# A change to a kernel

A Trainium2 kernel in raw Bass. Each change is traced through the code before it is run; then its result is given, and at the end why.

## The inputs

From the reference program:

~~~python
D_MODEL = 1024
BATCH = 1
SEQ = 256
DEPTH = 2
ATTN_WIDTH = D_MODEL // 2
RNN_WIDTH = D_MODEL - ATTN_WIDTH
DIFF_HEAD_DIM = 64
N_DIFF_HEADS = ATTN_WIDTH // (2 * DIFF_HEAD_DIM)
V_HEAD_DIM = 2 * DIFF_HEAD_DIM
ROT_DIM = DIFF_HEAD_DIM // 4
ROPE_THETA = 500000.0
LRU_BLOCK = 64
N_LRU_BLOCKS = RNN_WIDTH // LRU_BLOCK
CONV_WIDTH = 4
LRU_C = 8.0
D_FF = 4 * D_MODEL
PLE_DIM = 256
Q_BLOCK = 128
EPS = 1e-6
IN_WIDTH = 3 * ATTN_WIDTH + 2 * RNN_WIDTH
DEPTH_2 = 4
N_MIXERS = 3
N_A = (DEPTH_2 + 2) // 3
N_B = (DEPTH_2 + 1) // 3
N_C = DEPTH_2 // 3
N_HEADS = 16
HEAD_DIM = D_MODEL // N_HEADS
D_FF_2 = ((8 * D_MODEL // 3 + 127) // 128) * 128
ROT_DIM_2 = HEAD_DIM // 4
NEG = -1e30
MOBA_BLOCK = 256
MOBA_TOPK = 3
MOBA_Q_CHUNK = 32
MLA_Q_RANK = 384
MLA_KV_RANK = 256
MLA_NOPE = 64
MLA_ROPE = 32
MLA_V = 64
MLA_IN = MLA_Q_RANK + MLA_KV_RANK + MLA_ROPE
_drawn_inputs = setup_inputs
def setup_inputs(seed=0):
    out = dict(first_inputs(seed))
    for name, value in second_inputs(seed + 1).items():
        if name != "x":
            out[name + "_2"] = value
    return out
def setup_inputs(seed=0):
    import zlib
    import numpy as np
    out = dict(_drawn_inputs(seed))
    spreads = {}
    factors = {'lam_q': 3.231,
     'b_gate_a': 8.0,
     'b_gate_x': 8.0,
     'g_ple': 6.744,
     'norm_ffn1_2': 4.065,
     'norm_ffn2_2': 4.866,
     'mla_q_norm_2': 8.0,
     'mla_kv_norm_2': 8.0,
     'final_norm_2': 2.783}
    for name, (base, spread) in spreads.items():
        noise = np.random.default_rng([zlib.crc32(name.encode()), seed]).standard_normal(out[name].shape)
        drawn = base * np.exp(spread * noise) if base else spread * noise
        out[name] = __import__('jax').numpy.asarray(drawn.astype(out[name].dtype))
    for name, factor in factors.items():
        out[name] = (out[name] * factor).astype(out[name].dtype)
    return out
~~~

## The kernel

This version passes the check below. Parts that the changes do not touch are left out, as marked.

~~~python
import math
from contextlib import ExitStack
import numpy as np
import concourse.bass as bass
from concourse import mybir
P = 128
SEQ, D = 256, 1024
TT = SEQ // P
# ... lines 9 to 14 stand in the diff
PAIRS_A = D_FF_A // SEQ
PAIRS_B = D_FF_B // SEQ
HEADS, HD = 16, 64
# ... lines 18 to 21 left out
EPS = 1e-6
# ... lines 23 to 26 left out
CHUNKS_MIX_A, CHUNKS_PLE = 14, 5
CHUNKS_MLP, CHUNKS_FFN = 2 * PAIRS_A, 3 * PAIRS_B
CHUNKS_MIX_B = {"stick": 16, "moba": 16, "mla": 12}
N_CHUNKS = (DEPTH_A * (CHUNKS_MIX_A + CHUNKS_MLP + CHUNKS_PLE)
            + DEPTH_B * 2 * CHUNKS_FFN + sum(CHUNKS_MIX_B[m] for m in MIXERS))
# ... lines 32 to 41 stand in the diff
        self.known, self.take = known, take
        self.sems, self.count, self.marks = {}, {}, {}
# ... lines 44 to 48 left out
    def sig(self, name, key, by=1):
        sem = self.sem(name)
        self.count[name] += by
        assert (name, key) not in self.marks, (name, key)
        self.marks[name, key] = self.count[name]
        return sem, by
    def when(self, name, key):
        return self.sem(name), 1 if self.known is None else self.known[name, key]
# ... lines 57 to 69 left out
def write(nc, known, stream, x, pT, positions, gains, gains_T, lam_qk, lru_cols, gates, consts, out):
# ... lines 71 to 74 left out
    with ctx:
        def sb(name, shape, dt=f32):
            return ctx.enter_context(nc.sbuf_tensor(name, shape, dt))
        S = Signals(known, lambda name: ctx.enter_context(nc.semaphore(name)))
        sig, when = S.sig, S.when
        raw = sb("raw", [P, RAW, CH])
        w_hi = sb("w_hi", [P, SPLIT, CH], f32r)
        w_lo = sb("w_lo", [P, SPLIT, CH], f32r)
        h = sb("h", [P, TT, D])
        xn = sb("xn", [P, TT, D])
        xT = sb("xT", [P, KT, 2, SEQ], f32r)
        cat = sb("cat", [P, KT, 2, SEQ], f32r)
        big = sb("big", [P, 10256])
        gain = sb("gain", [P, D])
        gain_T = sb("gain_T", [P, N_NORMS + 1, KT])
        rb_diag = sb("rb_diag", [P, 2 * SEQ])
        rb, diag = rb_diag[:, 0:SEQ], rb_diag[:, SEQ:2 * SEQ]
        cst = sb("cst", [P, C_END])
        ropeA = sb("ropeA", [P, 2, SEQ])
        small = sb("small", [P, 256])
        lru_par = sb("lru_par", [P, DEPTH_A, L_END])
        bfc = sb("bfc", [P, 4, P], bf16)
        acc = ctx.enter_context(nc.psum_tensor("acc", [P, 4, 512], f32))
        tb = ctx.enter_context(nc.psum_tensor("tb", [P, 4, 512], f32))
# ... lines 99 to 101 left out
        def cut(at, *shape):
            n = int(np.prod(shape))
            v = big[:, at:at + n]
            if len(shape) == 2:
                return v.rearrange("p (a b) -> p a b", a=shape[0])
            if len(shape) == 3:
                return v.rearrange("p (a b c) -> p a b c", a=shape[0], b=shape[1])
            return v
# ... lines 110 to 132 left out
        ss, ms, rms, r0, r1, r2, rstd = [small[:, 2 * i:2 * i + 2] for i in range(7)]
        mx, nmx, sm, rs = [small[:, 16 + 32 * i:48 + 32 * i].rearrange("p (m t) -> p m t", t=2) for i in range(4)]
        lam = small[:, 144:146]
        sp8, sp8n = small[:, 146:154], small[:, 154:162]
        t8a, t8b = small[:, 162:170], small[:, 170:178]
        s8 = [small[:, 178 + 8 * i:186 + 8 * i] for i in range(6)]
        cf = small[:, 226:228]
        first_rstd, ss2 = small[:, 238:240], small[:, 240:242]
        row_scale = small[:, 236:238]
        dots = small[:, 228:232]
        dexp = small[:, 232:236]
        def split_hi(act, c, j=0, i=0):
            k = c + j
            if isinstance(i, int) and k + RAW * i >= N_CHUNKS:
                return
            act.wait_ge(raw_full[k % RAW], 16 * (k // RAW + 1) + 16 * i)
            if k >= SPLIT:
                act.wait_ge(chunk_used, k - SPLIT + 1 + RAW * i)
            act.activation(w_hi[:, k % SPLIT, :], raw[:, k % RAW, :], ACT.Copy).then_inc(hi_done, 1)
        def split_lo(dve, c, j=0, i=0):
            k = c + j
            if isinstance(i, int) and k + RAW * i >= N_CHUNKS:
                return
# ... lines 156 to 161 stand in the diff
            pool.tensor_tensor(w_lo[:, k % SPLIT, :], raw[:, k % RAW, :], w_hi[:, k % SPLIT, :],
                               ALU.subtract).then_inc(lo_done, 1)
        def used(eng, k, i=0):
# ... lines 165 to 171 stand in the diff
                order.sort(key=lambda step: step[1])
            for f, kt in order:
                at = kt * width + f * m
                hi, lo = w_hi[:, s, at:at + m], w_lo[:, s, at:at + m]
# ... lines 176 to 184 left out
                yield
        def columns(pe, *args, **kw):
# ... lines 187 to 199 stand in the diff
                    between[step]()
                a_hi = src(kt)[:, 0, t * P:(t + 1) * P]
                a_lo = src(kt)[:, 1, t * P:(t + 1) * P]
                if before_last is not None and (t, nn, kt) == (TT - 1, n - 1, 0):
# ... lines 204 to 210 left out
                if acc_done is not None and kt == kts - 1 and (t, nn) != (1, 1):
                    last.then_inc(*sig("acc_done", (acc_done, t, nn)))
# ... lines 213 to 219 left out
        def h_ready(eng, n, t, half):
            eng.wait_ge(*when("h_new", (n, t, half)))
# ... lines 222 to 231 left out
        def flip_lower(pe, n):
            def before_last():
                h_ready(pe, following(n), 1, 0)
                for t in range(TT):
                    flip(pe, following(n), t, 0)
            return before_last if n + 1 != N_NORMS - 1 else None
        def norm_pe(pe, n, last_kind):
            if last_kind is None:
                for t in range(TT):
                    flip(pe, n, t, 0)
            if last_kind == "ple":
                h_ready(pe, n, 1, 1)
# ... lines 244 to 256 stand in the diff
                h_ready(act, n, t, 1)
                to = xn[:, t, :] if n != BRIDGE + 1 else cut(4096 + D * t, D)
                act.activation(to, h[:, t, :], ACT.Square, accum_out=ss[:, t:t + 1]).then_inc(*sig("sumsq", (n, t)))
            if n == BRIDGE + 1:
                for t in range(TT):
                    act.wait_ge(*when("gained", t))
                    act.activation(cut(4096 + D * (2 + t), D), xn[:, t, :], ACT.Square,
                                   accum_out=ss2[:, t:t + 1]).then_inc(*sig("sumsq", (BRIDGE, t)))
                act.wait_ge(*when("meansq", BRIDGE))
                act.activation(rms, ms, ACT.Sqrt).then_inc(*sig("root", BRIDGE))
            act.wait_ge(*when("meansq", n))
            act.activation(rms, ms, ACT.Sqrt).then_inc(*sig("root", n))
        def spread_act(act, n, kind):
            if kind not in ("mlp", "ple", "end"):
                act.wait_ge(*when("spread", n))
                act.activation(rb, acc[:, 3, 0:SEQ] if kind == "ffn" else tb[:, 3, 0:SEQ], ACT.Copy).then_inc(*sig("rb", n))
        def spread(pe, n, to=tb[:, 3, 0:SEQ]):
            pe.wait_ge(*when("diag", n))
            pe.matmul(to, every, diag, start=True, stop=True).then_inc(*sig("spread", n))
        def newton(dve, root, mean, a, b, out_, key):
            dve.wait_ge(*when("root", key))
            dve.reciprocal(a, root).then_inc(*sig("own", (key, "rc")))
            dve.wait_ge(*when("own", (key, "rc")))
            dve.tensor_tensor(b, a, a, ALU.mult).then_inc(*sig("own", (key, "sq")))
            dve.wait_ge(*when("own", (key, "sq")))
            dve.tensor_tensor(b, b, mean, ALU.mult).then_inc(*sig("own", (key, "xm")))
            dve.wait_ge(*when("own", (key, "xm")))
            dve.tensor_scalar(b, b, -0.5, 1.5, ALU.mult, ALU.add).then_inc(*sig("own", (key, "nt")))
            dve.wait_ge(*when("own", (key, "nt")))
            dve.tensor_tensor(out_, b, a, ALU.mult).then_inc(*sig("own", (key, "rstd")))
            dve.wait_ge(*when("own", (key, "rstd")))
        def x_low(dve, n, b):
            dve.wait_ge(*when("x_hi", (n, b)))
            for kt in (2 * b, 2 * b + 1):
                last = dve.scalar_tensor_tensor(xT[:, kt, 1, :], tb[:, b, (kt % 2) * SEQ:(kt % 2 + 1) * SEQ],
                                                gain_T[:, n, kt:kt + 1], xT[:, kt, 0, :], ALU.mult, ALU.subtract)
            last.then_inc(*sig("x_lo", (n, b)))
        def norm_dve(dve, n, last_kind):
            for b in range(0 if last_kind is None else 1, 4):
                x_low(dve, n, b)
        def factor_dve(dve, n, kind):
            if n == BRIDGE + 1:
                for t in range(TT):
                    dve.wait_ge(*when("sumsq", (n, t)))
                dve.tensor_scalar(ms, ss, 1.0 / D, EPS, ALU.mult, ALU.add).then_inc(*sig("meansq", BRIDGE))
                newton(dve, rms, ms, r0, r1, first_rstd, BRIDGE)
                dve.tensor_tensor(r2, first_rstd, first_rstd, ALU.mult).then_inc(*sig("own", "bridge0"))
                for t in range(TT):
                    dve.wait_ge(*when("sumsq", (BRIDGE, t)))
                dve.wait_ge(*when("own", "bridge0"))
                dve.tensor_tensor(ss2, ss2, r2, ALU.mult).then_inc(*sig("own", "bridge1"))
                dve.wait_ge(*when("own", "bridge1"))
                dve.tensor_scalar(ms, ss2, 1.0 / D, EPS, ALU.mult, ALU.add).then_inc(*sig("meansq", n))
                newton(dve, rms, ms, r0, r1, rstd, n)
                dve.tensor_tensor(rstd, rstd, first_rstd, ALU.mult).then_inc(*sig("own", "bridge2"))
                dve.wait_ge(*when("own", "bridge2"))
            else:
                for t in range(TT):
                    dve.wait_ge(*when("sumsq", (n, t)))
                dve.tensor_scalar(ms, ss, 1.0 / D, EPS, ALU.mult, ALU.add).then_inc(*sig("meansq", n))
                newton(dve, rms, ms, r0, r1, rstd, n)
            if kind == "mlp":
                dve.tensor_tensor(row_scale, rstd, rstd, ALU.mult).then_inc(*sig("own", (n, "scale")))
                dve.wait_ge(*when("own", (n, "scale")))
            if kind == "ffn":
                dve.tensor_scalar(row_scale, rstd, 0.5, None, ALU.mult).then_inc(*sig("own", (n, "scale")))
                dve.wait_ge(*when("own", (n, "scale")))
            if kind == "ple":
# ... lines 325 to 339 stand in the diff
            a = dst.shape[1]
            return dve.tensor_tensor(dst, src, rb.unsqueeze(1).to_broadcast([P, a, SEQ]), ALU.mult)
        def x_ready(pe, n):
# ... lines 343 to 348 stand in the diff
        def residual(dve, n, c_last, scale=None):
            for nn in range(2):
                for t in range(TT):
                    if (t, nn) == (1, 1):
                        if n + 1 != N_NORMS - 1:
                            x_low(dve, n + 1, 0)
                        used(dve, c_last)
                    else:
                        dve.wait_ge(*when("acc_done", (c_last, t, nn)))
                    hv = h[:, t, nn * 512:(nn + 1) * 512]
                    dve.scalar_tensor_tensor(hv, acc[:, 2 * t + nn, :], 1.0 if scale is None else scale[:, t:t + 1], hv,
                                             ALU.mult, ALU.add).then_inc(*sig("h_new", (n + 1, t, nn)))
        def repeat(eng, turns, last_phase, body, at=0):
            apart = 1 if last_phase else 0
            with eng.Fori(at, turns - apart) as i:
# ... lines 364 to 372 stand in the diff
            order = [(f, kt) for f in range(2) for kt in range(KT)]
            if after is not None:
# ... lines 375 to 446 left out
        def ffn_pe(pe, f, c, n):
# ... lines 448 to 452 left out
            def turn(i, first=False):
                for j in range(2):
# ... lines 455 to 464 left out
                    down(pe, c + 4 + 3 * j, j, i, first=first and j == 0)
# ... lines 466 to 472 stand in the diff
                used(act, c + j, i)
                if k:
                    act.wait_ge(hid_p, bg + k + 2 * i)
                act.activation(two(f_bg), up_part(k or None, 0, 1), ACT.Copy).then_inc(hid_b, 1)
# ... lines 477 to 479 left out
            def low_up(k, j, i=0):
# ... lines 481 to 483 left out
                act.activation(two(f_bu), up_part(k, 1, 1), ACT.Copy).then_inc(hid_b, 1)
            def hidden(k, i=0):
                act.wait_ge(hid_t, base + 1 + k + 2 * i)
                act.activation(hid[:, k % 2, :, 0, :], two(f_hid), ACT.Copy).then_inc(hid_hi, 1)
# ... lines 488 to 504 left out
        def ffn_dve(dve, f, c, n):
# ... lines 506 to 539 left out
            def turn(i):
                for j in range(2):
# ... lines 542 to 546 left out
                    split_lo(dve, c, 3 + 3 * j + SPLIT, i)
                    hidden_lo(j + 1, i)
                    if j == 0 or not (isinstance(i, int) and i == LAST_TURN):
# ... lines 550 to 556 stand in the diff
            if kind in ("mlp", "ffn"):
                HT[kind, l], BG[kind, l], BB[kind, l] = at
                at[0] += PAIRS_A if kind == "mlp" else PAIRS_B
                at[1] += 0 if kind == "mlp" else PAIRS_B
                at[2] += PAIRS_A if kind == "mlp" else 2 * PAIRS_B
        def ple_pe(pe, l, c, n):
            for j in range(4):
                pe.wait_ge(*when("x_lo", (n, j)))
                rows(pe, c + j, acc_tn, lambda kt: xT[:, 2 * j + kt, :, :], 2, 2, j == 0, j == 3,
                     view=wide, acc_done=("gate", c) if j == 3 else None,
                     before_last=(lambda: flip(pe, n, 1, 1)) if j == 0 else None)
            pe.wait_ge(*when("p_lo", l))
            rows(pe, c + 4, lambda t, nn: tb[:, 2 * nn + t, :], lambda kt: cat[:, 6 + kt, :, :], 2, 2, True, True, view=wide,
                 acc_done=c + 4, before_last=flip_lower(pe, n))
        def ple_act(act, l, c, n):
            act.wait_ge(*when("p_in", l))
            act.activation(cat[:, 6:8, 0, :], p_in, ACT.Copy).then_inc(*sig("p_hi", l))
# ... lines 574 to 576 left out
            for nn in range(2):
                for t in range(TT):
# ... lines 579 to 582 left out
                    act.activation(xn[:, t, nn * 512:(nn + 1) * 512], acc[:, 2 * t + nn, :], ACT.Sigmoid,
                                   scale=rstd[:, t:t + 1]).then_inc(*sig("gate", (l, t, nn)))
# ... lines 585 to 598 left out
                    dve.tensor_tensor(g, tb[:, 2 * nn + t, :], g, ALU.mult).then_inc(*sig("own", ("ple", l, t, nn)))
                    dve.wait_ge(*when("own", ("ple", l, t, nn)))
                    dve.tensor_tensor(hv, hv, g, ALU.add).then_inc(*sig("h_new", (following(n), t, nn)))
# ... lines 602 to 653 left out
            def add(t, nn):
                hv = h[:, t, nn * 512:(nn + 1) * 512]
                dve.tensor_tensor(hv, acc_tn(t, nn), hv, ALU.add).then_inc(*sig("h_new", (n + 1, t, nn)))
# ... lines 657 to 683 left out
        PLAN = {"moba": plan(True, 24, 6), "stick": plan(False, 22, 6)}
# ... lines 685 to 713 left out
            def product(self, e, u, after=None):
                pe, i = self.pe, self.i
                if u == 0:
                    if e >= 3:
                        fed_taken(pe, self.kind, i, e - 3 if e < 5 else e - 2)
                    if e % 3 == 2:
                        self.at = self.v_by_steps(e)
                    else:
                        o = fed_bank(e)
                        self.at = columns_by_steps(pe, self.c + e, lambda f: o[:, f * SEQ:(f + 1) * SEQ],
                                                   2, KT, SEQ, after=after)
                next(self.at, None)
                if u == UNITS - 1:
                    next(self.at, None)
# ... lines 728 to 775 left out
            dve.tensor_tensor(b, b, cos, ALU.mult).then_inc(*sig("own", ("turn", i, e)))
# ... lines 777 to 889 left out
                    dve.tensor_reduce(mx[:, pair, 1], tb[:, 0:2, P:CAUSAL], AX.X, ALU.max).then_inc(*sig("own", ("mx", i, p)))
# ... lines 891 to 1009 left out
                    dve.tensor_scalar(L, z_banks(p), 0.0, None, ALU.max).then_inc(*sig("own", ("l", i, p)))
# ... lines 1011 to 1015 left out
                    dve.scalar_tensor_tensor(L, L, scale, e, ALU.mult, ALU.add).then_inc(*sig("own", ("m", i, p)))
# ... lines 1017 to 1252 left out
                dve.tensor_tensor(raw_ss, tb[:, k, 0:2], rstd2, ALU.mult).then_inc(*sig("own", ("lat_ss", i, k)))
# ... lines 1254 to 1256 left out
                dve.tensor_tensor(rk, s8[5][:, two_], rstd, ALU.mult).then_inc(*sig("own", ("lat_rk", i, k)))
# ... lines 1258 to 1265 left out
            dve.tensor_tensor(rstd2, rstd, rstd, ALU.mult).then_inc(*sig("own", ("rstd2", i)))
# ... lines 1267 to 1298 left out
        X0, X1, G0, Q0, K0, G1, Q1, K1, V0, V1, Y0, Y1, O0, O1 = range(CHUNKS_MIX_A)
# ... lines 1300 to 1313 left out
        def mix_a_pe(pe, l, c, n):
            def product(j, between={}, after=None):
                o = A_BANK[j]
                for u, _ in enumerate(columns_by_steps(pe, c + j, lambda f: o[:, f * SEQ:(f + 1) * SEQ], 2, KT, SEQ, after=after)):
                    if u in between:
                        between[u]()
# ... lines 1320 to 1361 left out
            def out_rows(j, between={}, **kw):
                at_ = 2 * ((j - Y0 + 2) % 4)
# ... lines 1364 to 1371 stand in the diff
            pe.wait_ge(*when("conv", (l, 3)))
            pe.wait_ge(*when("gates_in", l))
# ... lines 1374 to 1417 left out
        def mix_a_act(act, l, c, n):
# ... lines 1419 to 1422 left out
            def exps(hd):
# ... lines 1424 to 1426 left out
                for u in range(2):
                    m, dst = 2 * hd + u, probs[:, 2 * (hd % 2) + u, :]
                    act.activation(dst[:, 0:P], tb[:, u, 0:P], ACT.Exp, bias=nmx[:, m, 0:1], scale=HD ** -0.5,
                                   accum_out=sm[:, m, 0:1])
                    last = act.activation(dst[:, P:CAUSAL], tb[:, u, P:CAUSAL], ACT.Exp, bias=nmx[:, m, 1:2],
                                          scale=HD ** -0.5, accum_out=sm[:, m, 1:2])
                last.then_inc(*sig("exps", ("a", l, hd)))
            def flip_copy(hd):
# ... lines 1435 to 1437 left out
                act.activation(att_T[:, 0:CAUSAL], tb[:, 2, 0:CAUSAL], ACT.Copy).then_inc(*sig("flip_out", ("a", l, hd)))
            def values(j):
                used(act, c + j)
                g = j - V0
                for t in range(TT):
                    last = act.activation(a_v[:, t, g * SEQ:(g + 1) * SEQ], A_BANK[j][:, t * SEQ:(t + 1) * SEQ], ACT.Copy,
                                          scale=rstd[:, t:t + 1])
                last.then_inc(*sig("v_out", ("a", l, g)))
            def squares(hd):
                act.wait_ge(*when("o_out", (l, hd)))
                for t in range(TT):
                    last = act.activation(a_dump[:, 2 * hd + t, :], a_o[:, t, hd * P:(hd + 1) * P], ACT.Square,
                                          accum_out=s8[2][:, 2 * hd + t:2 * hd + t + 1])
                last.then_inc(*sig("o_sq", (l, hd)))
            def root(g):
                act.wait_ge(*when("o_ms", (l, g)))
                act.activation(s8[1][:, 4 * g:4 * g + 4], s8[0][:, 4 * g:4 * g + 4], ACT.Sqrt)\
                   .then_inc(*sig("root", ("a", l, g)))
            def cat_high(g):
# ... lines 1457 to 1465 stand in the diff
            raw_copy(K0)
            split_hi(act, c, K0 + SPLIT)
# ... lines 1468 to 1471 left out
            act.wait_ge(*when("gates", (l, 1)))
            for t in range(4):
                last = act.activation(a_i[:, t, :], i_bank(t), ACT.Sigmoid, bias=par[:, L_BX + t:L_BX + t + 1])
            last.then_inc(*sig("gate_sig", l))
            act.wait_ge(*when("own_act", ("r", l, 3)))
            for t in range(4):
                act.activation(a_a[:, t, :], a_r[:, t, :], ACT.Exp, scale=sp8n[:, 4 * l + t:4 * l + t + 1])
                last = act.activation(a_th[:, t, :], a_r[:, t, :], ACT.Tanh, scale=sp8[:, 4 * l + t:4 * l + t + 1])
            last.then_inc(*sig("own_act", ("th", l)))
            act.wait_ge(*when("own_act", ("th", l)))
            act.activation(a_r[:, :, :], a_a[:, :, :], ACT.Square).then_inc(*sig("decay", l))
# ... lines 1483 to 1485 left out
            act.activation(a_th[:, :, :], a_th[:, :, :], ACT.Sqrt).then_inc(*sig("lru_root", l))
            raw_copy(Q1)
            act.wait_ge(*when("a_taken", (l, G0)))
# ... lines 1489 to 1518 left out
        def mix_a_dve(dve, l, c, n):
# ... lines 1520 to 1531 left out
            def conv(t):
                dve.wait_ge(*when("a_taken", (l, X0 if t < 2 else X1)))
                for k_ in range(4):
                    src = a_x[:, t, k_:k_ + SEQ]
                    w = par[:, L_CONV + 4 * k_ + t:L_CONV + 4 * k_ + t + 1]
                    if k_ == 0:
                        ins = dve.tensor_scalar(a_xc[:, t, :], src, w, par[:, L_CONVB + t:L_CONVB + t + 1], ALU.mult, ALU.add)
                    else:
                        dve.wait_ge(*when("own", ("cv", l, t, k_ - 1)))
                        ins = dve.scalar_tensor_tensor(a_xc[:, t, :], src, w, a_xc[:, t, :], ALU.mult, ALU.add)
# ... lines 1542 to 1546 left out
                dve.tensor_reduce(mx[:, pair, 1], tb[:, 0:2, P:CAUSAL], AX.X, ALU.max).then_inc(*sig("own", ("mx", "a", l, hd)))
                dve.wait_ge(*when("own", ("mx", "a", l, hd)))
                dve.tensor_scalar(nmx[:, pair, :], mx[:, pair, :], -(HD ** -0.5), None, ALU.mult).then_inc(*sig("top", ("a", l, hd)))
            def weights(hd):
# ... lines 1551 to 1558 left out
                dve.scalar_tensor_tensor(p1[:, P:CAUSAL], p1[:, P:CAUSAL], cf[:, 1:2], p0[:, P:CAUSAL], ALU.mult,
                                         ALU.add).then_inc(*sig("weights", ("a", l, hd)))
# ... lines 1561 to 1566 left out
            def sub_norm(g):
# ... lines 1568 to 1570 left out
                dve.tensor_scalar(s8[0][:, four], s8[2][:, four], 1.0 / P, EPS, ALU.mult, ALU.add).then_inc(*sig("o_ms", (l, g)))
                newton(dve, s8[1][:, four], s8[0][:, four], s8[3][:, four], s8[4][:, four], s8[5][:, four], ("a", l, g))
                for hd in (2 * g, 2 * g + 1):
                    for t in range(TT):
                        o = a_o[:, t, hd * P:(hd + 1) * P]
                        last = dve.tensor_scalar(o, o, s8[5][:, 2 * hd + t:2 * hd + t + 1], None, ALU.mult)
                last.then_inc(*sig("o_normed", (l, g)))
            def cat_low(g):
# ... lines 1579 to 1585 stand in the diff
            conv(1)
# ... lines 1587 to 1592 stand in the diff
            take(G0)
            split_lo(dve, c, G0 + SPLIT)
# ... lines 1595 to 1599 left out
            dve.tensor_tensor(a_i[:, :, :], a_i[:, :, :], a_xc[:, :, :], ALU.mult).then_inc(*sig("own", ("ix", l)))
# ... lines 1601 to 1603 left out
            dve.scalar_tensor_tensor(a_th[:, :, :], a_r[:, :, :], 1.0, a_th[:, :, :], ALU.add, ALU.mult).then_inc(*sig("lru_m", l))
# ... lines 1605 to 1609 left out
            dve.tensor_tensor(a_i[:, :, :], a_i[:, :, :], a_th[:, :, :], ALU.mult).then_inc(*sig("own", ("b", l)))
# ... lines 1611 to 1623 left out
            for g in range(2):
                part = slice(2 * g, 2 * g + 2)
                dve.tensor_tensor(a_gr[:, part, :], a_gr[:, part, :], a_xc[:, part, :], ALU.mult).then_inc(*sig("lru_y", (l, g)))
            weights(2)
            for g in range(2):
                part = slice(2 * g, 2 * g + 2)
# ... lines 1630 to 1646 left out
        def start_act(act):
            act.wait_ge(*when("dots", 0))
            act.activation(dexp, dots, ACT.Exp).then_inc(*sig("dexp", 0))
            act.wait_ge(*when("lam_abs", 0))
            act.activation(t8b, t8a, ACT.Exp, scale=-1.0).then_inc(*sig("own_act", "st0"))
            act.wait_ge(*when("own_act", "st0"))
            act.activation(t8b, t8b, ACT.Ln, bias=1.0).then_inc(*sig("lam_ln", 0))
# ... lines 1654 to 1666 stand in the diff
            own(dve.tensor_tensor(prod, cut(0, 256), cut(256, 256), ALU.mult))
# ... lines 1668 to 1673 stand in the diff
                g = lru_par[:, l, L_SUB:L_END]
                own(dve.tensor_tensor(lam[:, l:l + 1], dexp[:, 2 * l + 1:2 * l + 2], dexp[:, 2 * l:2 * l + 1], ALU.subtract))
                own(dve.tensor_scalar(lam[:, l:l + 1], lam[:, l:l + 1], -init, None, ALU.add))
                own(dve.tensor_scalar(g, g, 1.0 - init, None, ALU.mult))
            own(dve.tensor_scalar(sp8.rearrange("p (l t) -> p l t", l=2), lru_par[:, :, L_LAM:L_SUB], -1.0, 0.0, ALU.mult, ALU.max))
            dve.wait_ge(*when("lam_ln", 0))
# ... lines 1680 to 1685 stand in the diff
            magic = 1.5 * 2.0 ** 23
            own(dve.tensor_scalar(turns, ang, 1.0 / (2 * math.pi), magic, ALU.mult, ALU.add))
            own(dve.tensor_scalar(turns, turns, magic, None, ALU.subtract))
# ... lines 1689 to 1691 left out
            for part in (p1, p2, p3):
                own(dve.scalar_tensor_tensor(ang, turns, -part, ang, ALU.mult, ALU.add))
# ... lines 1694 to 1700 stand in the diff
               "mla": (mla_pe, mla_act, mla_dve)}
        raw_full = [S.sem(f"raw_full{s}") for s in range(RAW)]
        hi_done, lo_done, chunk_used = S.sem("hi_done"), S.sem("lo_done"), S.sem("chunk_used")
# ... lines 1704 to 1707 left out
        def _(sp):
            xv = x.rearrange("(t p) d -> p t d", p=P)
            for t in range(TT):
# ... lines 1711 to 1733 stand in the diff
                    pool.dma_start(a_bd, gates[l, :, :]).then_inc(*sig("gates_in", l, 16))
                if n == BRIDGE + 1:
                    pool.wait_ge(*when("gain_in", BRIDGE))
                    for t in range(TT):
                        pool.wait_ge(*when("h_new", (n, t, 1)))
                        pool.tensor_tensor(xn[:, t, :], h[:, t, :], gain[:, :], ALU.mult).then_inc(*sig("gained", t))
                if kind == "mlp":
                    pool_lo(pool, c + CHUNKS_MLP - 2 + SPLIT)
                if kind == "ffn" and l != 2 * DEPTH_B - 1:
                    pool_lo(pool, c + CHUNKS_FFN - 2 + SPLIT)
# ... lines 1744 to 1749 stand in the diff
                        pool.tensor_copy(m_k[HD:P, 8 * g:8 * g + 8, :],
                                         kr_buf[HD:P, :].unsqueeze(1).to_broadcast([P - HD, 8, SEQ]))\
# ... lines 1752 to 1757 stand in the diff
            pe.wait_ge(*when("ident_in", 0))
            for kind, l, c, n in PHASES[:-1]:
                norm_pe(pe, n, last_kind)
                MIX[kind][0](pe, l, c, n)
# ... lines 1762 to 1787 stand in the diff
            dve.wait_ge(*when("x_in0", 0))
            for t in range(TT):
                dve.wait_ge(*when(f"x_in{t}", 0))
                for half_ in range(2):
# ... lines 1792 to 1818 stand in the diff
                    MIX[kind][2](dve, l, c, n)
                last_kind = kind
# ... lines 1821 to 1860 left out
    kt = w.shape[0] // P
# ... lines 1862 to 1889 left out
        kind = MIXERS[i]
# ... lines 1891 to 1914 left out
    gains = []
# ... lines 1916 to 1959 left out
~~~

## The check

Each version is built for the chip and then run in the instruction-level simulator with its race detector on. The run must end, and the outputs must be finite and agree with the reference within bounds. A version can fail by a data race, a semaphore race, a deadlock, NaN or inf, wrong values, a read of memory that it has not written, or a refusal by the build. The simulator fills memory that was never written with NaN and refuses most reads of bytes that still belong to an earlier tile.

## Change 1, to the kernel above

~~~diff
--- before.py
+++ after.py
@@ -9,6 +9,7 @@
 KT = D // P
 CH = 2048
 RAW, SPLIT = 6, 3
+HALF = CH // 2
 DEPTH_A, DEPTH_B = 2, 4
 D_FF_A = 4 * D
 D_FF_B = ((8 * D // 3 + 127) // 128) * 128
@@ -32,10 +33,9 @@
 assert N_CHUNKS % RAW == 0
 BRIDGE = 3 * DEPTH_A
 N_NORMS = 3 * DEPTH_A + 1 + 3 * DEPTH_B + 1
-C_ID, C_ROT, C_FOLD, C_TRI, C_ALL, C_STRICT, C_CAUSNEG, C_STRNEG = [i * P for i in range(8)]
-C_COSM, C_SINM, C_TURN = [8 * P + i * SEQ for i in range(3)]
-C_FREQ = 8 * P + 3 * SEQ
-C_END = C_FREQ + 1
+C_ID, C_FREQ = 0, P
+C_ROT, C_FOLD, C_TRI, C_ALL, C_STRICT, C_CAUSNEG, C_STRNEG = [P + 1 + i * P for i in range(7)]
+C_COSM, C_SINM, C_TURN, C_END = [8 * P + 1 + i * SEQ for i in range(4)]
 L_CONV, L_CONVB, L_BA, L_BX, L_LAM, L_SUB, L_END = 0, 16, 20, 24, 28, 32, 33
 class Signals:
     def __init__(self, known, take):
@@ -156,6 +156,15 @@
             dve.wait_ge(hi_done, k + 1 + RAW * i)
             dve.tensor_tensor(w_lo[:, k % SPLIT, :], raw[:, k % RAW, :], w_hi[:, k % SPLIT, :],
                               ALU.subtract).then_inc(lo_done, 1)
+        def half_hi(act, j):
+            act.wait_ge(*(when("half_in", 0) if j == 0 else (raw_full[0], 16)))
+            p = slice(j * HALF, (j + 1) * HALF)
+            act.activation(w_hi[:, 0, p], raw[:, 0, p], ACT.Copy).then_inc(*(sig("half_hi", 0) if j == 0 else (hi_done, 1)))
+        def half_lo(dve, j):
+            dve.wait_ge(*(when("half_hi", 0) if j == 0 else (hi_done, 1)))
+            p = slice(j * HALF, (j + 1) * HALF)
+            dve.tensor_tensor(w_lo[:, 0, p], raw[:, 0, p], w_hi[:, 0, p],
+                              ALU.subtract).then_inc(*(sig("half_lo", 0) if j == 0 else (lo_done, 1)))
         def pool_lo(pool, k):
             pool.wait_ge(hi_done, k + 1)
             pool.wait_ge(lo_done, k)
@@ -165,7 +174,10 @@
             eng.wait_ge(chunk_used, k + 1 + RAW * i)
         def columns_by_steps(pe, c, dst, tiles, kts, width, i=0, src=None, m=P, after=None):
             src = xT if src is None else src
-            pe.wait_ge(lo_done, c + 1 + RAW * i)
+            if c == 0:
+                pe.wait_ge(*when("half_lo", 0))
+            else:
+                pe.wait_ge(lo_done, c + 1 + RAW * i)
             s = c % SPLIT
             order = [(f, kt) for f in range(tiles) for kt in range(kts)]
             if after is not None:
@@ -187,13 +199,13 @@
             for _ in columns_by_steps(pe, *args, **kw):
                 pass
         def rows(pe, c, dst, src, kts, n, start, stop, i=0, view=None, acc_done=None, after=None, before_last=None,
-                 between=None):
+                 between=None, by_tile=False):
             pe.wait_ge(lo_done, c + 1 + RAW * i)
             s = c % SPLIT
             order = [(t, nn, kt) for t in range(TT) for nn in range(n) for kt in range(kts)]
             if after is not None:
                 order.sort(key=lambda step: step[2])
-            elif acc_done is not None:
+            elif acc_done is not None and not by_tile:
                 order.sort(key=lambda step: step[1])
             for step, (t, nn, kt) in enumerate(order):
                 if between is not None and step in between:
@@ -244,13 +256,15 @@
             flip(pe, n, 0, 1)
             if n == 0:
                 flip(pe, n, 1, 1)
+        def x_high(act, n, b):
+            act.wait_ge(*when("transposed", (n, b)))
+            for kt in (2 * b, 2 * b + 1):
+                last = act.activation(xT[:, kt, 0, :], tb[:, b, (kt % 2) * SEQ:(kt % 2 + 1) * SEQ], ACT.Copy,
+                                      scale=gain_T[:, n, kt:kt + 1])
+            last.then_inc(*sig("x_hi", (n, b)))
         def norm_act(act, n):
             for b in range(4):
-                act.wait_ge(*when("transposed", (n, b)))
-                for kt in (2 * b, 2 * b + 1):
-                    last = act.activation(xT[:, kt, 0, :], tb[:, b, (kt % 2) * SEQ:(kt % 2 + 1) * SEQ], ACT.Copy,
-                                          scale=gain_T[:, n, kt:kt + 1])
-                last.then_inc(*sig("x_hi", (n, b)))
+                x_high(act, n, b)
         def factor_act(act, n):
             for t in range(TT):
                 h_ready(act, n, t, 0)
@@ -325,15 +339,10 @@
                 dve.nop().then_inc(*sig("rstd", n))
             elif kind == "mlp":
                 pass
-            elif kind != "end":
+            else:
                 for t in range(TT):
                     last = dve.tensor_scalar(diag[:, t * P:(t + 1) * P], ident, rstd[:, t:t + 1], -0.125, ALU.mult, ALU.mult)
                 last.then_inc(*sig("diag", n))
-            else:
-                dve.wait_ge(*when("gain_in", n))
-                for t in range(TT):
-                    dve.scalar_tensor_tensor(xn[:, t, :], h[:, t, :], rstd[:, t:t + 1], gain[:, :],
-                                             ALU.mult, ALU.mult).then_inc(*sig("normed", (n, t)))
         def by_rb(dve, dst, src, n, first):
             if first:
                 dve.wait_ge(*when("rb", n))
@@ -343,6 +352,8 @@
             def after(kt):
                 if kt == 2 and n:
                     flip(pe, n, 1, 1)
+                if kt == KT // 2 and n == 0:
+                    pe.wait_ge(lo_done, 1)
                 if kt % 2 == 0:
                     pe.wait_ge(*when("x_lo", (n, kt // 2)))
             return after
@@ -364,9 +375,9 @@
                 body(i)
             for i in range(turns - apart, turns):
                 body(i)
-        def down(pe, c, k_slot, i=0, first=False, last=False, before_last=None):
+        def down(pe, c, k_slot, i=0, first=False, last=False, before_last=None, by_tile=False):
             rows(pe, c, acc_tn, lambda kt: hid[:, k_slot, kt, :, :], 2, 2, first, last, i, wide,
-                 acc_done=c if last else None, before_last=before_last)
+                 acc_done=c if last else None, before_last=before_last, by_tile=by_tile)
         def up(pe, c, banks, i=0, after=None):
             pe.wait_ge(lo_done, c + 1 + RAW * i)
             s = c % SPLIT
@@ -466,7 +477,8 @@
             turn(0, True)
             repeat(pe, (PAIRS_B - 1) // 2, f == 2 * DEPTH_B - 1, turn, 1)
             pe.wait_ge(hid_lo, base + PAIRS_B)
-            down(pe, c + CHUNKS_FFN - 1, (PAIRS_B - 1) % 2, last=True, before_last=flip_lower(pe, n))
+            down(pe, c + CHUNKS_FFN - 1, (PAIRS_B - 1) % 2, last=True, before_last=flip_lower(pe, n),
+                 by_tile=f == 2 * DEPTH_B - 1)
         def ffn_act(act, f, c, n):
             base, bg = HT[("ffn", f)], BG[("ffn", f)]
             def low_gate(k, j, i=0):
@@ -550,7 +562,67 @@
                         split_lo(dve, c, 4 + 3 * j + SPLIT, i)
             LAST_TURN = (PAIRS_B - 1) // 2 - 1
             repeat(dve, LAST_TURN + 1, True, turn)
-            residual(dve, n, c + CHUNKS_FFN - 1, row_scale)
+            if f < 2 * DEPTH_B - 1:
+                residual(dve, n, c + CHUNKS_FFN - 1, row_scale)
+            else:
+                end_dve(dve, n, c + CHUNKS_FFN - 1)
+        END = N_NORMS - 1
+        e_ss, e_ms, e_rms, e_r0, e_r1, e_rstd = [s8[i] for i in range(6)]
+        def end_dve(dve, n, c_last):
+            def add(t, nn):
+                if (t, nn) == (1, 1):
+                    used(dve, c_last)
+                else:
+                    dve.wait_ge(*when("acc_done", (c_last, t, nn)))
+                hv = h[:, t, nn * 512:(nn + 1) * 512]
+                dve.scalar_tensor_tensor(hv, acc[:, 2 * t + nn, :], row_scale[:, t:t + 1], hv,
+                                         ALU.mult, ALU.add).then_inc(*sig("h_new", (END, t, nn)))
+            def mean(t):
+                dve.wait_ge(*when("sumsq", (END, t)))
+                dve.tensor_tensor(e_ss[:, 4 + t:5 + t], e_ss[:, 2 * t:2 * t + 1], e_ss[:, 2 * t + 1:2 * t + 2],
+                                  ALU.add).then_inc(*sig("own", ("end", t)))
+                dve.wait_ge(*when("own", ("end", t)))
+                dve.tensor_scalar(e_ms[:, t:t + 1], e_ss[:, 4 + t:5 + t], 1.0 / D, EPS, ALU.mult,
+                                  ALU.add).then_inc(*sig("meansq", (END, t)))
+            def factor(t):
+                one = slice(t, t + 1)
+                newton(dve, e_rms[:, one], e_ms[:, one], e_r0[:, one], e_r1[:, one], e_rstd[:, one], (END, t))
+                dve.nop().then_inc(*sig("end_rstd", t))
+            add(0, 0)
+            add(0, 1)
+            add(1, 0)
+            mean(0)
+            add(1, 1)
+            factor(0)
+            mean(1)
+            factor(1)
+            dve.wait_ge(*when("end_gained", (1, 0)))
+            dve.tensor_scalar(xn[:, 1, 0:512], xn[:, 1, 0:512], e_rstd[:, 1:2], None, ALU.mult).then_inc(*sig("normed", (1, 0)))
+        def end_act(act):
+            for t in range(TT):
+                for nn in range(2):
+                    h_ready(act, END, t, nn)
+                    part = slice(nn * 512, (nn + 1) * 512)
+                    last = act.activation(cut(D * t + 512 * nn, 512), h[:, t, part], ACT.Square,
+                                          accum_out=e_ss[:, 2 * t + nn:2 * t + nn + 1])
+                last.then_inc(*sig("sumsq", (END, t)))
+                if t == 0:
+                    act.preload_act_table_set("sqrt_and_others")
+                act.wait_ge(*when("meansq", (END, t)))
+                act.activation(e_rms[:, t:t + 1], e_ms[:, t:t + 1], ACT.Sqrt).then_inc(*sig("root", (END, t)))
+            for t in range(TT):
+                act.wait_ge(*when("end_rstd", t))
+                act.wait_ge(*when("end_gained", (t, 1)))
+                part = slice(0, D) if t == 0 else slice(512, D)
+                act.activation(xn[:, t, part], xn[:, t, part], ACT.Copy, scale=e_rstd[:, t:t + 1])\
+                   .then_inc(*sig("normed", (t, 1)))
+        def end_pool(pool):
+            pool.wait_ge(*when("gain_in", END))
+            for t in range(TT):
+                for nn in range(2):
+                    part = slice(nn * 512, (nn + 1) * 512)
+                    h_ready(pool, END, t, nn)
+                    pool.tensor_tensor(xn[:, t, part], h[:, t, part], gain[:, part], ALU.mult).then_inc(*sig("end_gained", (t, nn)))
         HT, BG, BB = {}, {}, {}
         at = [0, 0, 0]
         for kind, l, c, n in PHASES:
@@ -1364,8 +1436,8 @@
                 rows(pe, c + j, acc_tn, lambda kt: cat[:, at_ + kt, :, :], 2, 2, j == Y0, j == O1, view=wide,
                      between=between, **kw)
             product(X0, after=x_ready(pe, n))
-            product(X1, {7: lambda: spread(pe, n)})
-            product(G0)
+            product(X1)
+            product(G0, {8 if l == 0 else 2: lambda: spread(pe, n)})
             pe.wait_ge(*when("rb", n))
             product(Q0)
             product(K0, {7: lambda: rotate(Q0)})
@@ -1457,9 +1529,12 @@
                 act.wait_ge(*when("o_T", (l, g)))
                 act.activation(cat[:, 2 * g:2 * g + 2, 0, :], two(tb[:, g, :]), ACT.Copy, scale=par[:, L_SUB:L_END])\
                    .then_inc(*sig("cat_hi", ("a", l, g)))
-            split_hi(act, c, X0 + SPLIT)
+            if l:
+                split_hi(act, c, X0 + SPLIT)
             spread_act(act, n, "mix_a")
             split_hi(act, c, X1 + SPLIT)
+            if l == 0:
+                start_act(act)
             split_hi(act, c, G0 + SPLIT)
             raw_copy(Q0)
             split_hi(act, c, Q0 + SPLIT)
@@ -1579,7 +1654,8 @@
                 dve.wait_ge(*when("cat_hi", ("a", l, g)))
                 dve.scalar_tensor_tensor(cat[:, 2 * g:2 * g + 2, 1, :], two(tb[:, g, :]), par[:, L_SUB:L_END],
                                          cat[:, 2 * g:2 * g + 2, 0, :], ALU.mult, ALU.subtract).then_inc(*sig("cat_lo", ("a", l, g)))
-            split_lo(dve, c, X0 + SPLIT)
+            if l:
+                split_lo(dve, c, X0 + SPLIT)
             take(X0)
             take(X1)
             conv(0)
@@ -1587,6 +1663,9 @@
             split_lo(dve, c, X1 + SPLIT)
             conv(2)
             conv(3)
+            if l == 0:
+                start_factors(dve)
+                dve.wait_ge(*when("sines", 0))
             dve.tensor_tensor(rb_cos, rb, ropeA[:, 0, :], ALU.mult)
             dve.tensor_tensor(rb_sin, rb, ropeA[:, 1, :], ALU.mult).then_inc(*sig("own", ("tables", l)))
             dve.wait_ge(*when("own", ("tables", l)))
@@ -1654,13 +1733,16 @@
             act.wait_ge(*when("angle", 0))
             act.activation(ropeA[:, 1, :], cut(1024, SEQ), ACT.Sin)
             act.activation(ropeA[:, 0, :], cut(1536, SEQ), ACT.Sin).then_inc(*sig("sines", 0))
-        def start_dve(dve):
+        def in_turn(dve, part):
             steps = [0]
             def own(ins):
                 steps[0] += 1
-                ins.then_inc(*sig("own", ("start", steps[0])))
-                dve.wait_ge(*when("own", ("start", steps[0])))
-            dve.wait_ge(*when("start_in", 2))
+                ins.then_inc(*sig("own", (part, steps[0])))
+                dve.wait_ge(*when("own", (part, steps[0])))
+            return own
+        def start_dots(dve):
+            own = in_turn(dve, "dots")
+            dve.wait_ge(*when("start_in", 1))
             dve.wait_ge(*when("gain_T_in", 0))
             own(dve.tensor_tensor(gain_T[:, BRIDGE + 1, :], gain_T[:, BRIDGE + 1, :], gain_T[:, BRIDGE, :], ALU.mult))
             prod = cut(512, 256)
@@ -1668,6 +1750,8 @@
             dve.tensor_reduce(dots, prod.rearrange("p (a d) -> p a d", a=4), AX.X, ALU.add).then_inc(*sig("dots", 0))
             dve.scalar_tensor_tensor(t8a.rearrange("p (l t) -> p l t", l=2), lru_par[:, :, L_LAM:L_SUB], -1.0,
                                      lru_par[:, :, L_LAM:L_SUB], ALU.mult, ALU.max).then_inc(*sig("lam_abs", 0))
+        def start_factors(dve):
+            own = in_turn(dve, "factors")
             dve.wait_ge(*when("dexp", 0))
             for l in range(DEPTH_A):
                 init = 0.8 - 0.6 * math.exp(-0.3 * l)
@@ -1680,6 +1764,10 @@
             own(dve.tensor_tensor(sp8, sp8, t8b, ALU.add))
             own(dve.tensor_scalar(sp8, sp8, 8.0, None, ALU.mult))
             own(dve.tensor_scalar(sp8n, sp8, -1.0, None, ALU.mult))
+        def start_angles(dve):
+            own = in_turn(dve, "angles")
+            dve.wait_ge(*when("places_in", 0))
+            dve.wait_ge(*when("ident_in", 0))
             ang, turns, angc, tmp = cut(1024, SEQ), cut(1280, SEQ), cut(1536, SEQ), cut(1792, SEQ)
             own(dve.tensor_copy(ang, ropeA[:, 1, :].bitcast(mybir.dt.int32)))
             own(dve.tensor_scalar(ang, ang, cst[:, C_FREQ:C_FREQ + 1], None, ALU.mult))
@@ -1694,7 +1782,6 @@
             own(dve.tensor_scalar(ang, ang, 3.1415925, -3.1415925, ALU.min, ALU.max))
             own(dve.scalar_tensor_tensor(tmp, ang, -1.0, ang, ALU.mult, ALU.max))
             dve.tensor_scalar(angc, tmp, -1.0, math.pi / 2, ALU.mult, ALU.add).then_inc(*sig("angle", 0))
-            dve.wait_ge(*when("sines", 0))
         MIX = {"mix_a": (mix_a_pe, mix_a_act, mix_a_dve), "mlp": (mlp_pe, mlp_act, mlp_dve),
                "ple": (ple_pe, ple_act, ple_dve), "ffn": (ffn_pe, ffn_act, ffn_dve),
                "stick": (stick_pe, stick_act, stick_dve), "moba": (moba_pe, moba_act, moba_dve),
@@ -1711,23 +1798,29 @@
                 sp.dma_start(h[:, t, :], xv[:, t, :]).then_inc(*sig(f"x_in{t}", 0, 16))
             def load(k, row):
                 sp.dma_start(raw[:, k, :], stream[row, :, :]).then_inc(raw_full[k], 16)
-            for k in range(RAW):
+            sp.dma_start(raw[:, 0, 0:HALF], stream[0, :, 0:HALF]).then_inc(*sig("half_in", 0, 16))
+            sp.dma_start(raw[:, 0, HALF:CH], stream[0, :, HALF:CH]).then_inc(raw_full[0], 16)
+            load(1, 1)
+            sp.dma_start(cst[:, C_ROT:C_END], consts[:, C_ROT:C_END]).then_inc(*sig("const_in", 0, 16))
+            for k in range(2, RAW):
                 load(k, k)
             with sp.Fori(0, N_CHUNKS // RAW - 1) as i:
                 for k in range(RAW):
                     sp.wait_ge(lo_done, k + 1 + RAW * i)
                     load(k, i * RAW + (RAW + k))
             for t in range(TT):
-                sp.wait_ge(*when("normed", (N_NORMS - 1, t)))
+                sp.wait_ge(*when("normed", (t, 1)))
+                if t:
+                    sp.wait_ge(*when("normed", (t, 0)))
                 sp.dma_start(out[t * P:(t + 1) * P, :], xn[:, t, :]).then_inc(*sig("stored", t, 16))
             sp.wait_ge(*when("stored", TT - 1))
         @block.gpsimd
         def _(pool):
             pool.memset(a_x[:, :, 0:3], 0.0).then_inc(*sig("zeroed", "x"))
+            pool.dma_start(ropeA[:, 1, :].bitcast(mybir.dt.int32), positions.partition_broadcast(P)).then_inc(*sig("places_in", 0, 16))
+            pool.wait_ge(raw_full[1], 16)
             pool.dma_start(lru_par[:, :, :], lru_cols).then_inc(*sig("start_in", 0, 16))
-            pool.dma_start(ropeA[:, 1, :].bitcast(mybir.dt.int32), positions.partition_broadcast(P)).then_inc(*sig("start_in", 1, 16))
-            pool.dma_start(cut(0, 512), lam_qk.partition_broadcast(P)).then_inc(*sig("start_in", 2, 16))
-            pool.dma_start(gain[:, :], gains[0, :].partition_broadcast(P)).then_inc(*sig("gain_in", BRIDGE, 16))
+            pool.dma_start(cut(0, 512), lam_qk.partition_broadcast(P)).then_inc(*sig("start_in", 1, 16))
             for kind, l, c, n in PHASES:
                 if kind == "mix_a":
                     pool.wait_ge(*when("sumsq", (n, 1)))
@@ -1744,6 +1837,8 @@
                 if kind == "ple":
                     pool.wait_ge(*when("h_new", (n - 1, 1, 1)))
                     pool.dma_start(p_in, pT[l, :, :, :]).then_inc(*sig("p_in", l, 16))
+                    if l == DEPTH_A - 1:
+                        pool.dma_start(gain[:, :], gains[0, :].partition_broadcast(P)).then_inc(*sig("gain_in", BRIDGE, 16))
                 if kind == "mla":
                     pool.wait_ge(*when("kr_done", l))
                     for g in range(2):
@@ -1752,6 +1847,8 @@
                             .then_inc(*sig("k_rope", (l, g)))
                     pool.wait_ge(*when("h_new", (n + 1, 1, 1)))
                     pool.dma_start(gain[:, :], gains[1, :].partition_broadcast(P)).then_inc(*sig("gain_in", N_NORMS - 1, 16))
+                if kind == "end":
+                    end_pool(pool)
         @block.tensor
         def _(pe):
             last_kind = None
@@ -1762,26 +1859,32 @@
                 last_kind = kind
         @block.scalar
         def _(act):
-            act.dma_start(cst[:, 0:P], consts[:, 0:P]).then_inc(*sig("ident_in", 0, 16))
+            act.dma_start(cst[:, 0:C_ROT], consts[:, 0:C_ROT]).then_inc(*sig("ident_in", 0, 16))
             act.dma_start(gain_T[:, :, :], gains_T).then_inc(*sig("gain_T_in", 0, 16))
-            act.dma_start(cst[:, P:C_END], consts[:, P:C_END]).then_inc(*sig("const_in", 0, 16))
+            act.preload_act_table_set("sqrt_and_others")
             act.wait_ge(*when("gain_T_in", 0))
             last_kind = None
             for kind, l, c, n in PHASES:
+                if n == 0:
+                    x_high(act, n, 0)
+                    half_hi(act, 0)
+                    x_high(act, n, 1)
+                    x_high(act, n, 2)
+                    half_hi(act, 1)
+                    x_high(act, n, 3)
+                    for k in range(1, SPLIT + 1):
+                        split_hi(act, k)
+                elif kind != "end":
+                    norm_act(act, n)
+                    split_hi(act, c, -1 + SPLIT)
                 if kind != "end":
-                    norm_act(act, n)
-                if n == 0:
-                    for k in range(SPLIT):
-                        split_hi(act, k)
-                else:
-                    split_hi(act, c, -1 + SPLIT)
-                factor_act(act, n)
-                if n == 0:
-                    start_act(act)
+                    factor_act(act, n)
                 if kind not in ("ffn", "mla", "mix_a"):
                     spread_act(act, n, kind)
                 if kind != "end":
                     MIX[kind][1](act, l, c, n)
+                else:
+                    end_act(act)
                 last_kind = kind
         @block.vector
         def _(dve):
@@ -1792,27 +1895,35 @@
                     dve.nop().then_inc(*sig("h_new", (0, t, half_)))
             last_kind = None
             for kind, l, c, n in PHASES:
-                if kind != "end":
-                    norm_dve(dve, n, last_kind)
                 if n == 0:
-                    for k in range(SPLIT):
-                        split_lo(dve, k)
+                    x_low(dve, n, 0)
+                    half_lo(dve, 0)
+                    x_low(dve, n, 1)
+                    x_low(dve, n, 2)
+                    half_lo(dve, 1)
+                    x_low(dve, n, 3)
+                    split_lo(dve, 1)
+                    start_angles(dve)
+                    split_lo(dve, 2)
+                    split_lo(dve, 3)
                     dve.wait_ge(*when("const_in", 0))
                     dve.tensor_copy(bfc[:, 0, :], ident)
                     dve.tensor_copy(bfc[:, 1, :], cst[:, C_CAUSNEG:C_CAUSNEG + P])
                     dve.tensor_copy(bfc[:, 2, :], cst[:, C_STRNEG:C_STRNEG + P]).then_inc(*sig("masks", 0))
-                else:
+                elif kind != "end":
+                    norm_dve(dve, n, last_kind)
                     if last_kind not in ("ffn", "mlp"):
                         split_lo(dve, c, -2 + SPLIT)
-                    elif kind != "end":
+                    else:
                         dve.wait_ge(lo_done, c - 1 + SPLIT)
                     if kind != "mlp":
                         split_lo(dve, c, -1 + SPLIT)
-                factor_dve(dve, n, kind)
+                if kind != "end":
+                    factor_dve(dve, n, kind)
                 if kind == "mlp":
                     split_lo(dve, c, -1 + SPLIT)
                 if n == 0:
-                    start_dve(dve)
+                    start_dots(dve)
                 if kind == "mix_a":
                     dve.wait_ge(*when("zeroed", "x"))
                 if kind != "end":
~~~

### Trace

1. Hunks in order.
- `HALF = 1024`; the `C_*` columns are re-laid with `C_FREQ` at 128.
- `half_hi`/`half_lo` halve chunk 0 (`raw`, `w_hi`, `w_lo` slot 0; semaphores `half_in`, `half_hi`, `half_lo`, `raw_full[0]`, `hi_done`, `lo_done`).
- `columns_by_steps` waits on `half_lo` for chunk 0; `rows` and `down` gain `by_tile`.
- `x_high` is factored out; `factor_dve` loses its end branch; `x_ready` gains a `lo_done` wait.
- The last ffn calls `end_dve`; `end_act` and `end_pool` are new (`h`, `xn`, `gain`, `s8`, `big`; `sumsq`, `meansq`, `root`, `end_rstd`, `end_gained`, `normed`).
- `spread` moves into G0; `start_act` and `start_factors` move into mix_a.
- `start_dve` splits in three; the sp, pool, scalar and vector prologues are reordered; the stores wait on `normed`.

2. Constants. The seven names start at 129, 257, ..., 897, ending at 1025. `C_COSM` = 1025, `C_END` = 1025 + 768 = 1793. The old end was 1024 + 768 + 1 = 1793. The first DMA brings 0:129, ident and freq, under `ident_in`; the second brings 129:1793 under `const_in`. `start_angles` reads `C_FREQ` after `ident_in`. The mask copies wait for `const_in`. Every written column is covered.

3. Does PE read a half of chunk 0 before it exists? `at = kt * width + f * m` with width 256 puts kt 0..3 in columns 0:1024 and kt 4..7 in 1024:2048. `half_lo` covers the first range. At kt == 4 the hook runs `pe.wait_ge(lo_done, 1)`, which `half_lo(1)` increments. Closed by that line. `raw_full[0]` receives 16 only from the second half, and chunk 6 adds the next 16, so later counts `16 * (k // RAW + 1)` agree.

4. Does the prologue deadlock? ACT: x_high 0, half 0, x_high 1 and 2, half 1, x_high 3, splits 1, 2, 3. Split 3 needs `chunk_used >= 1`, which X0 gives after `lo_done >= 1` and the four `x_lo`. DVE produces these before its split 1. `start_angles` needs `places_in`, issued by pool before its wait on `raw_full[1]`. DVE splits 2 and 3 need `hi_done` 3 and 4, both reachable. X0+SPLIT = 3 is then done once, since both calls in mix_a are under `if l`. No cycle.

5. Spread inside G0. PE writes `tb[:, 3, 0:256]` at step 8 or 2. Could G0 itself use that bank? `A_BANK` is left out. The old order spread in X1 and ran G0 before `pe.wait_ge(*when("rb", n))`, with ACT still reading tb 3, so a passing kernel could not have G0 there. The diag comes from `factor_dve`, before which lo_done already reaches c+3 for G0. The moved spread neither collides nor blocks.

6. Startup pieces. `start_in` now counts 16 for lru_par and 32 for lam_qk; the wait on key 1 is 32, so both have landed. `start_dots` precedes mix_a on DVE, ACT's `start_act` comes after the split of chunk 4, and DVE's `start_factors` follows conv, split 4 included. ACT's split 4 needs `chunk_used` 2 only. Whether `take` writes overlap `cut(1024, ...)` while ACT evaluates the sines depends on views in left-out lines; not decidable here.

7. End, arithmetic. `e_ss` columns 0..3 receive the four half sums, 4 and 5 the totals; the mean and newton columns are t. Pool multiplies `h` by `gain` in SBUF, legal for it. ACT scales tile 0 whole and columns 512:1024 of tile 1; DVE scales 0:512 of tile 1 after `end_gained (1, 0)`. ACT waits `end_gained (t, 1)`, and that semaphore has pool alone as incrementer, so the count implies (t, 0). The values cover both tiles once.

8. `by_tile` order. Left in natural order, the steps finish (0,0), (0,1), (1,0), (1,1), matching `add` in `end_dve`. `before_last` is None at the final norm by `flip_lower`. ACT's squares go to `cut(0, ...)` while PE may still read `hid`; the address of `hid` is left out, so this stays open.

9. Now `normed`. `sig` keeps one semaphore and one running count per name: `self.count[name] += by`, `self.marks[name, key] = self.count[name]`. The scalar block is written before the vector block, and `end_act` emits `(0, 1)` -> 1 and `(1, 1)` -> 2. `end_dve` later emits `(1, 0)` -> 3. The sync engine therefore waits for `normed >= 1`, stores tile 0, then waits for >= 2 and >= 3.

10. Is the DVE increment ordered after ACT's first? DVE's last chain: `root (END, 1)`, five newton operations, `end_gained (1, 0)`, `tensor_scalar`. ACT, after issuing root (END, 1), waits `end_rstd 0` and `end_gained (0, 1)` and then copies 1024 columns. The DVE path has no wait on `normed (0, 1)` or on any ACT instruction after root (END, 1). Engines run independently and order only through semaphores, as the Trainium skill's architecture page says. So DVE's increment may bring `normed` from 0 to 1 and meet the wait meant for ACT's tile 0.

11. Does a later line close it? The third wait, at 3, closes tile 1 since all increments are then in. The first wait has nothing behind it: the store of `xn[:, 0, :]` follows `normed >= 1` directly. Elsewhere the code keeps engines apart by name (`own` and `own_act`), and where DVE and pool share `lo_done`, pool waits `lo_done` at k first. `normed` has neither guard.

12. Weighing. The shared `normed` count is in the printed lines on every schedule as an unordered pair of increments, though the timing of values may still be lucky. A detector should report the wait at 1 as satisfiable by two different increments. The open overlaps in `big` (steps 6 and 8) are only possible data races. The forecast is a semaphore race on `normed`.

Verdict before the run: it fails with a semaphore race (chance of passing: 12 in 100).

### Result

The version failed with a data race.

~~~text
RaceCondition: Single-core race (core 0)
READ(small) without proper synchronization with prior op WRITE(small) which is DVE instruction #67, but this READ is only synchronized with DVE instructions through #57.
Prior Instruction I-13184 : DVE TensorScalarPtr wait:S[own]>=37 out=[dt.float32@small_set+154:[[256, 128], [1, 8]]] in=[dt.float32@small_set+146:[[256, 128], [1, 8]], -1] op0=AluOpType.mult reverse0=False op1=AluOpType.bypass reverse1=False apply_transpose=False is_tensor_scalar_addr=False is_scalar_tensor_tensor=False is_tensor_tensor_scan=False negate_second_output=False  update:S[own]++1
Current Instruction I-10870 : ACT Activation wait:S[own_act]>=5 out=[dt.float32@big_set+7168:[[10256, 128], [1, 256]]] in=[dt.float32@big_set+5120:[[10256, 128], [1, 256]], 0, dt.float32@small_set+154:[[256, 128], [1, 1]], 0] func=ActivationFunctionType.Exp 
~~~

## Trying a fix

The message's ACT Exp (own_act>=5) reads `small` column 154, the first of `sp8n`. DVE #67 (own>=37) writes columns 154 to 161; ACT is synchronized only through #57. The writer is the last line of `start_factors`. The change put that call behind `conv(3)` by `start_factors(dve)` in `mix_a_dve`. `gates` follows `conv`, and `own_act` concerns ACT alone, so neither printed wait before the Exp covers it. A repair must carry DVE's completion to ACT before the loop that reads `sp8n` and `sp8`; a signal behind the final `own` keeps the new placement. `normed` has a related gap at the end: the store's wait at 1, meant for ACT's tile 0, can be met by DVE's `(1, 0)`, as steps 9 to 11 hold. That half gets its own semaphore.

~~~diff
--- before.py
+++ after.py
@@ -598,5 +598,5 @@
             factor(1)
             dve.wait_ge(*when("end_gained", (1, 0)))
-            dve.tensor_scalar(xn[:, 1, 0:512], xn[:, 1, 0:512], e_rstd[:, 1:2], None, ALU.mult).then_inc(*sig("normed", (1, 0)))
+            dve.tensor_scalar(xn[:, 1, 0:512], xn[:, 1, 0:512], e_rstd[:, 1:2], None, ALU.mult).then_inc(*sig("normed_dve", (1, 0)))
         def end_act(act):
             for t in range(TT):
@@ -1550,4 +1550,5 @@
             last.then_inc(*sig("gate_sig", l))
             act.wait_ge(*when("own_act", ("r", l, 3)))
+            act.wait_ge(*when("lru_factors", 0))
             for t in range(4):
                 act.activation(a_a[:, t, :], a_r[:, t, :], ACT.Exp, scale=sp8n[:, 4 * l + t:4 * l + t + 1])
@@ -1765,4 +1766,5 @@
             own(dve.tensor_scalar(sp8, sp8, 8.0, None, ALU.mult))
             own(dve.tensor_scalar(sp8n, sp8, -1.0, None, ALU.mult))
+            dve.nop().then_inc(*sig("lru_factors", 0))
         def start_angles(dve):
             own = in_turn(dve, "angles")
@@ -1812,5 +1814,5 @@
                 sp.wait_ge(*when("normed", (t, 1)))
                 if t:
-                    sp.wait_ge(*when("normed", (t, 0)))
+                    sp.wait_ge(*when("normed_dve", (t, 0)))
                 sp.dma_start(out[t * P:(t + 1) * P, :], xn[:, t, :]).then_inc(*sig("stored", t, 16))
             sp.wait_ge(*when("stored", TT - 1))
~~~

The `nop` follows DVE's wait on the `sp8n` write, so ACT's new wait orders both factor tables before Exp and Tanh. ACT has already issued `start_act`, which feeds `start_factors`, so no cycle appears. `normed` then counts ACT alone: 1 and 2; `normed_dve` reaches 1. Two more semaphores are taken. The main risk is a hidden overlap of `big` between `end_act` squares and `hid`, whose views are left out. Chance of passing: 77 in 100.

The patched version passed the check.

The run confirms the order for the factor tables, and no further fault appeared; the patched version was not run on a chip. The patch cures the fault and gives up nothing of the change. The `normed_dve` hunks were not tested alone, so no run proves them. That `gates` follows `conv` rests partly on left-out lines: the wait on `("conv", (l, 3))` is printed, the increment of `gates` is not. The signal could also sit on the `sp8n` write itself, in place of the `nop`.

## Why change 1 failed

Engines order only through semaphores, as the Trainium skill's architecture page says. Before the change, `start_dve` computed the factors first and `angle` afterwards, so ACT's `act.wait_ge(*when("angle", 0))` in `start_act` covered both tables. The change computes the angles in the prologue, ahead of the factors, so that wait now covers nothing of them. A chip could read stale scales (not run).

The trace in hindsight. Step 6 went wrong. It set down where `start_dots`, `start_act` and `start_factors` run and checked `start_in` and `chunk_used`, but never asked who reads what `start_factors` writes. The printed `scale=sp8n[...]` and `scale=sp8[...]` name the reader, and the removed order in `start_dve` shows what `angle` used to cover.

Steps 9 to 11 hold against the printed code: here, where every increment of `normed` is 1, an increment that the wait at 1 does not count is safe only when it is ordered after that wait or after the increment counted, and DVE's `(1, 0)` was ordered after neither. The failing run stopped at the earlier race and did not report it. The patched version counts that half under its own name. Step 12 ranked it first because step 6 had missed the earlier fault, so the forecast of a semaphore race was wrong about the report.

To carry over. When a change splits a start-up routine and moves its parts, list everything that each old cross-engine wait covered by coming after it in program order. Then find, for each value in a moved part, the wait that now stands before its reader on the other engine.
